# A change to a kernel

A Trainium2 kernel in Tile for eight cores. Each change is traced through the code before it is run; then its result is given, and at the end why.

## The inputs

From the reference program:

~~~python
D_MODEL = 1024
BATCH = 1
SEQ = 512
DEPTH = 1
GRID_W = 64
CTX_LEN = 256
NA_HEADS = 8
NA_HEAD_DIM = 64
NA_WIN_ROWS = 8
NA_WIN_COLS = 16
GDN_HEADS = 4
GDN_HEAD_DIM = 128
GDN_CONV = 5
GDN_CHUNK = 64
D_FF = 2816
N_MOD = 9
ROPE_THETA = 10000.0
LN_EPS = 1e-6
NORM_EPS = 1e-6
DEEPNORM_ALPHA = (2 * DEPTH) ** 0.25
DEEPNORM_BETA = (8 * DEPTH) ** -0.25
NA_W = NA_HEADS * NA_HEAD_DIM
GDN_W = GDN_HEADS * GDN_HEAD_DIM
IN_SIZES = (NA_W, NA_W, NA_W, 3 * GDN_W, GDN_W, 2 * GDN_HEADS, 2 * GDN_HEADS, D_MODEL, D_MODEL)
kernel_name = 'hybrid_natten_gdn_macaron_dit_layer'
_drawn_inputs = setup_float32
def setup_float32(seed: int = 0) -> dict:
    key = jax.random.key(0)
    ks = jax.random.split(key, 22)
    f32 = jnp.float32
    def nrm(k, shape, scale=1.0):
        return jax.random.normal(k, shape, f32) * scale
    n_in = sum(IN_SIZES)
    dt = jnp.exp(jax.random.uniform(ks[14], (DEPTH, 2, GDN_HEADS), f32, math.log(1e-3), math.log(1e-1)))
    return {
        'x': nrm(ks[0], (BATCH, SEQ, D_MODEL)),
        'c': nrm(ks[1], (BATCH, D_MODEL)),
        'ctx': nrm(ks[2], (BATCH, CTX_LEN, D_MODEL)),
        'c_ctx': nrm(ks[3], (D_MODEL,)),
        'w_ada': nrm(ks[4], (DEPTH, D_MODEL, N_MOD * D_MODEL), 0.5 * D_MODEL ** -0.5),
        'b_ada': nrm(ks[5], (DEPTH, N_MOD * D_MODEL), 0.02),
        'ln_g': 1.0 + nrm(ks[6], (DEPTH, 3, D_MODEL), 0.02),
        'ln_b': nrm(ks[7], (DEPTH, 3, D_MODEL), 0.02),
        'ffn1_w_in': nrm(ks[8], (DEPTH, D_MODEL, 2 * D_FF), D_MODEL ** -0.5),
        'ffn1_w_out': nrm(ks[9], (DEPTH, D_FF, D_MODEL), DEEPNORM_BETA * D_FF ** -0.5),
        'w_in': nrm(ks[10], (DEPTH, D_MODEL, n_in), D_MODEL ** -0.5),
        'na_rpb': nrm(ks[11], (DEPTH, NA_HEADS, 2 * NA_WIN_ROWS - 1, 2 * NA_WIN_COLS - 1), 0.1),
        'gdn_conv_w': nrm(ks[12], (DEPTH, GDN_CONV, 3 * GDN_W), GDN_CONV ** -0.5),
        'gdn_a_log': jnp.log(jax.random.uniform(ks[13], (DEPTH, 2, GDN_HEADS), f32, 1.0, 16.0)),
        'gdn_dt_bias': dt + jnp.log(-jnp.expm1(-dt)),
        'gdn_norm_w': 1.0 + nrm(ks[15], (DEPTH, GDN_HEAD_DIM), 0.02),
        'w_pa': nrm(ks[16], (DEPTH, NA_W, D_MODEL), NA_W ** -0.5),
        'w_pb': nrm(ks[17], (DEPTH, GDN_W, D_MODEL), GDN_W ** -0.5),
        'w_o': nrm(ks[18], (DEPTH, D_MODEL, D_MODEL), DEEPNORM_BETA * D_MODEL ** -0.5),
        'ffn2_w_in': nrm(ks[19], (DEPTH, D_MODEL, 2 * D_FF), D_MODEL ** -0.5),
        'ffn2_w_out': nrm(ks[20], (DEPTH, D_FF, D_MODEL), DEEPNORM_BETA * D_FF ** -0.5),
    }
def setup_float32(seed=0):
    import zlib
    import numpy as np
    out = dict(_drawn_inputs(seed))
    spreads = {}
    factors = {'ctx': 5.743,
     'c_ctx': 3.452,
     'b_ada': 7.221,
     'na_rpb': 8.0,
     'gdn_a_log': 5.941,
     'gdn_dt_bias': 3.325,
     'gdn_norm_w': 8.0}
    for name, (base, spread) in spreads.items():
        noise = np.random.default_rng([zlib.crc32(name.encode()), seed]).standard_normal(out[name].shape)
        drawn = base * np.exp(spread * noise) if base else spread * noise
        out[name] = __import__('jax').numpy.asarray(drawn.astype(out[name].dtype))
    for name, factor in factors.items():
        out[name] = (out[name] * factor).astype(out[name].dtype)
    return out
def setup_inputs():
    return {k: jnp.asarray(v).astype(jnp.bfloat16) for k, v in setup_float32(0).items()}
~~~

## The kernel

This version passes the check below. Parts that the changes do not touch are left out, as marked.

~~~python
import math
import numpy as np
import ml_dtypes
import concourse.bass as bass
from concourse import mybir
from concourse.libnrt import (
    PhysicalAddress,
    TRN2_NUM_CORES_PER_NODE as NODE,
    get_dma_mask_from_physical,
    logical_to_physical_core_id,
)
from contextlib import ExitStack
from concourse.kernels.custom_comms.operand import DstId, remote_transfer
BF = mybir.dt.bfloat16
F32 = mybir.dt.float32
A = mybir.AluOpType
AF = mybir.ActivationFunctionType
AX = mybir.AxisListType
GROUPS = [list(range(8))]
D = 1024
ALPHA = 2.0 ** 0.25
# ... lines 22 to 24 left out
def input_shard_spec():
    allc = ("core_a", "core_b", "hbm")
    quad = ("core_b", "hbm")
    return {
        "x": (None, "core_a", None),
        "ctx": (None, "core_a", None),
# ... lines 31 to 36 left out
def _consts():
# ... lines 38 to 45 left out
    before = [i[:, None] < i[None, :], i[:, None] > i[None, :]]
    m = np.zeros((2, 128, 2, 128), np.float32)
    linc = np.zeros((2, 128, 128), np.float32)
# ... lines 49 to 52 left out
        linc[d] = inc
# ... lines 54 to 67 left out
    mk = np.zeros((128, 3, 32), np.float32)
    kb = [0, 8, 24, 32]
    for q in range(4):
        for r in range(8):
            for x in range(16):
# ... lines 73 to 75 left out
                mk[r * 16 + x, (0, 1, 1, 2)[q]] = np.where((wk >= s) & (wk < s + 16), 0.0, NEG)
    parts = [("namask", mk), ("lvl", c.pop("lvl")), ("cossin", c.pop("cossin")), ("permT", c.pop("permT"))]
    c["pack"] = np.concatenate([p.astype(np.float32).reshape(128, -1) for _, p in parts], 1).astype(NPBF)
    del c["identf"]
    pmt = np.zeros((2, 128, 2, 128), np.float32)
    for q in range(2):
        r = np.arange(128)
        pmt[q, r, 0, (r + 64 * q) % 128] = 1.0
        own, other = 32 * q + np.arange(32), 32 - 32 * q + np.arange(32)
        pmt[q, other, 1, np.arange(32)] = 1.0
        pmt[q, 64 + np.arange(64), 1, 32 + np.arange(64)] = 1.0
        pmt[q, own, 1, 96 + np.arange(32)] = 1.0
# ... lines 88 to 93 left out
def kernel(tc, ins, outs, dbg=None):
    nc = tc.nc
    E = mybir.EngineType
    with tc.manual_schedule(engines={E.SP}):
        _body(tc, ins, outs, dbg)
def _body(tc, ins, outs, dbg):
    nc = tc.nc
    V, S, P, T, Y = nc.vector, nc.scalar, nc.gpsimd, nc.tensor, nc.sync
    ds = bass.ds
# ... lines 103 to 109 left out
    def behind(ins_, first):
        tc.add_manual_dep(ins_.ins, first.ins.name, NOSYNC, reason="activation table order")
        return ins_
    with ExitStack() as es:
        sb = es.enter_context(tc.sbuf_pool(name="sb", bufs=1))
        wp = es.enter_context(tc.sbuf_pool(name="wp", bufs=1))
        tp = es.enter_context(tc.sbuf_pool(name="tp", bufs=2))
        ps = es.enter_context(tc.psum_pool(name="ps", bufs=1))
        dr = es.enter_context(tc.tile_pool(name="dr", bufs=1, space=bass.MemoryType.DRAM))
        def tile(shape, dt, name, tag=None):
            return sb.tile(shape, dt, name=name, tag=tag or name)
        def tmp(shape, dt, name, bufs=2):
            return tp.tile(shape, dt, name=name, tag=name, bufs=bufs)
        def mm_ps(shape, dt=F32, name="mm"):
            return ps.tile(shape, dt, name=name, tag="mm", bufs=2)
        def acc_ps(shape, dt=F32, name="acc"):
            return ps.tile(shape, dt, name=name, tag="acc", bufs=3)
        def na_ps(shape, dt=F32, name="na"):
# ... lines 128 to 131 left out
        def yd(dst, src, after=None):
            d_ = Y.dma_start(out=dst, in_=src)
            if after is not None:
                tc.add_manual_dep(d_.ins, after.ins.name, SYNC, reason="keep the queue short before an exchange")
            return d_
        def warm(n, bank=None):
            w_ = (bank or na_ps)([128, 512], F32, "warm")
            for _ in range(n):
                T.matmul(w_[:].rearrange("p (a b) -> p a b", a=4), identb[:], identb[:].unsqueeze(1).to_broadcast([128, 4, 128]), start=True, stop=True)
        nstream = [0]
        def bcast_x(pairs, **kw):
            nstream[0] += 1
            with tc.collective(replica_groups=GROUPS, shared_outs=[d for d, _ in pairs], sems=1, stream=f"b{nstream[0]}") as cc:
# ... lines 145 to 147 left out
                cc.wait_inc(cc.sems[0], inc, acquire=[d for d, _ in pairs])
        def p2p(outs_, sends, own=False):
            nstream[0] += 1
            with tc.collective(replica_groups=GROUPS, shared_outs=outs_, sems=len(sends) + own, stream=f"p{nstream[0]}") as cc:
                cnts = []
                loc = dict(local_sem=cc.sems[len(sends)]) if own else {}
                srcs = {}
                for pi, mk in enumerate(sends):
                    cnt = set()
                    for arm in tc.SwitchCoreId([mybir.EngineType.Pool], n=4 * NODE):
# ... lines 158 to 160 left out
                        for rel, src, dst in mk(r):
                            pp = logical_to_physical_core_id((lg - r + (r ^ rel)) % NODE, arm.node_id_4 & 1, trn_type="TRN2")
                            pa = PhysicalAddress.from_phys(pp)
                            mask = get_dma_mask_from_physical(arm.pa.phys, pp)
                            n += bin(mask).count("1")
                            cc.remote_dma_fused(
                                [
                                    remote_transfer(
                                        dst_ids=[DstId(rid=arm.pa.rid, pnc=pa.pnc)],
# ... lines 170 to 178 left out
                        if own and pi == len(sends) - 1:
# ... lines 180 to 189 left out
        S.dma_start(out=cvec[:, 0:1], in_=ins["c"].rearrange("a p -> p a"))
        S.dma_start(out=cvec[:, 1:2], in_=ins["c_ctx"].rearrange("(p a) -> p a", a=1))
# ... lines 192 to 195 left out
        S.dma_start(out=badar[:], in_=ins["b_ada"][0].rearrange("(b p) -> b p", p=128))
        pid = Y.partition_id()
        par = pid % 2
        hh = pid // 2
        pq = hh % 2
        gidx = par * 4 + hh
        xt = [tile([128, D], BF, f"xt{i}") for i in range(3)]
        for i in range(2):
            yd(xt[i][:], ins["x"][0, ds(pq * 128 if i == 0 else 128 - pq * 128, 128), :])
        yd(wada[:, 0:2048], ins["w_ada"][0, :, 0:2048])
        for i in range(2):
            yd(xt[2][i * 64 : i * 64 + 64, :], ins["ctx"][0, ds(pq * 64 if i == 0 else 64 - pq * 64, 64), :])
        slots = tile([128, 2, 128], BF, "slots")
        yd(slots[:], K["slots"][ds(par, 1)].rearrange("o p a b -> p (o a) b"))
# ... lines 210 to 226 left out
        for i, v in enumerate((EPS, EPS / (ALPHA * ALPHA), -0.5 * math.log(128.0), 0.0, 128 * EPS * 4 * EPS)):
            V.memset(epsb[:, i : i + 1], v)
        FSEG = ((0, 0, 256), (768, 2816, 256), (256, 256, 448), (1024, 2816 + 256, 384), (704, 2816 + 640, 64))
        def ffn_in(name):
            w1 = wp.tile([128, 8, 1408], BF, name=name + "_w1", tag="w1")
            src = ins[name + "_w_in"][0].rearrange("(k p) n -> p k n", p=128)
            qd = (pid % 4) * 704
            def load(segs, after=None):
                for dst, o, n in segs:
                    yd(w1[:, :, dst : dst + n], src[:, :, ds(qd + o, n)], after)
                    after = None
            return w1, load
        def ffn_out(name, after=None):
            w2 = wp.tile([128, 6, D], BF, name=name + "_w2", tag="w2")
            src2 = ins[name + "_w_out"][0]
            yd(w2[:, 0:5, :], src2[0:640, :].rearrange("(k p) n -> p k n", p=128), after)
            yd(w2[64:128, 5, :], src2[640:704, :])
            m_ = P.memset(w2[0:64, 5, :], 0.0)
            if after is not None:
                tc.add_manual_dep(m_.ins, after.ins.name, SYNC, reason="keep the exchanges first on Pool")
            return w2
        def yload(name, shape, dt, src):
            t_ = tile(shape, dt, name)
            yd(t_[:], src)
            return t_
        def ln_rows(i, after=None):
            if i:
                t_ = tile([128, 2, 512], BF, f"lngb{i}", "lngb")
                for q, nm in enumerate(("ln_g", "ln_b")):
                    for h_ in range(2):
                        yd(t_[h_ * 64 : (h_ + 1) * 64, q, :], ins[nm][0, i, h_ * 512 : (h_ + 1) * 512].partition_broadcast(64), after)
                        after = None
                return t_
            t_ = tile([96, 2, D], BF, f"lngb{i}", "lngb")
            yd(t_[:, 0, :], ins["ln_g"][0, i].partition_broadcast(96), after)
            yd(t_[:, 1, :], ins["ln_b"][0, i].partition_broadcast(96))
            return t_
        w1a, load1 = ffn_in("ffn1")
        load1(FSEG[0:1])
        convr = yload("convr", [15, 128], BF, ins["gdn_conv_w"][0].rearrange("j (t n) -> (j t) n", t=3)[:, ds(hh * 128, 128)])
        rpbT = tile([63, 15], BF, "rpbT")
        P.memset(rpbT[:], 0.0)
        yd(rpbT[16:47, :], ins["na_rpb"][0].rearrange("h a b -> b h a")[:, ds(pid, 1), :].rearrange("b h a -> b (h a)"))
        def rsqrt_act(dst, src, eps_col, n, scale=1.0, fold=3):
            i_ = S.activation(dst, src, AF.Ln, bias=epsb[0:n, eps_col : eps_col + 1], scale=scale)
            if "lnexp" in st8:
                behind(i_, st8["lnexp"])
            S.activation(dst, dst, AF.Exp, scale=-0.5, bias=epsb[0:n, fold : fold + 1])
        ec = tile([128, 2], F32, "ec")
        V.tensor_scalar(out=ec[:], in0=cvec[:], scalar1=-80.0, scalar2=None, op0=A.max)
        S.activation(ec[:], ec[:], AF.Exp, scale=-1.0)
        lnmark = [None]
        st8 = {}
        def ln_stats(src_halves, n, eps_col, mid=None):
            st = tmp([128, 2, 6], F32, "st", bufs=3)
            for h_, s_ in enumerate(src_halves):
                V.bn_stats(out=st[0:n, h_, :], in_=s_)
                if mid and h_ == 0:
                    mid()
            mv = tmp([128, 2], F32, "mv", bufs=3)
            lnmark[0] = V.bn_aggr(out=mv[0:n, :], in_=st[0:n, :, :])
            rs = tmp([128, 1], F32, "rstd", bufs=3)
            rsqrt_act(rs[0:n, :], mv[0:n, 1:2], eps_col, n)
            return mv, rs
        modT = tile([128, 72, 2], F32, "modT")
        sts = [ln_stats([xt[0][:, 0:512], xt[0][:, 512:1024]], 128, 0)]
        V.tensor_scalar(out=ec[:], in0=ec[:], scalar1=1.0, scalar2=None, op0=A.add)
        V.reciprocal(ec[:], ec[:])
        sc = tile([128, 2], BF, "sc")
        V.tensor_tensor(out=sc[:], in0=ec[:], in1=cvec[:], op=A.mult)
        def norm0():
            nb = tmp([128, 1], F32, "nb")
            V.tensor_scalar(out=nb[:], in0=sts[0][0][:, 0:1], scalar1=sts[0][1][:, 0:1], scalar2=-1.0, op0=A.mult, op1=A.mult)
            S.activation(xn[0][:], xt[0][:], AF.Identity, scale=sts[0][1][:, 0:1], bias=nb[:, 0:1])
        xn = [tile([128, D], BF, f"xn{i}", ("x230", "x231", "x1")[i]) for i in range(3)]
        sts.append(ln_stats([xt[1][:, 0:512], xt[1][:, 512:1024]], 128, 0, norm0))
        bps = na_ps([128, 72], BF, "bps")
        T.transpose(bps[:], badar[:], identb[0:72, 0:72])
        badaT = tile([128, 72], F32, "badaT")
        def ada_mm(b0, b1, name):
            n = b1 - b0
            p_ = na_ps([128, n, 2], F32, "ada_ps")
            for b in range(b0, b1):
# ... lines 310 to 321 stand in the diff
        ytab = dr.tile([8, 63, 8], BF, name="ytab")
        rsrc = bass.AP(tensor=rpbT[:].tensor, offset=rpbT[:].offset + 7, ap=[list(rpbT[:].ap[0]), [-1, 8], [1, 8]])
        yd(ytab[:].rearrange("r p f -> p r f"), rsrc)
# ... lines 325 to 330 stand in the diff
        normw = yload("normw", [128, 1], BF, ins["gdn_norm_w"].rearrange("a p -> p a"))
        parity = yload("parity", [128, 1], F32, K["parity"][:, ds(par, 1)])
        linc = yload("linc", [128, 128], F32, K["linc"][ds(par, 1)].rearrange("o p b -> p (o b)"))
        dmask = yload("dmask", [128, 2, 128], BF, K["dmask"][ds(par, 1)].rearrange("o p a b -> p (o a) b"))
        pack = yload("pack", [128, 2144], BF, K["pack"][:])
        namask = pack[:, 0:96].rearrange("p (a b) -> p a b", a=3)
        lvl = pack[:, 96:992].rearrange("p (a b) -> p a b", a=7)
        cossin = pack[:, 992:2016].rearrange("p (a b) -> p a b", a=2)
        permT = pack[:, 2016:2144]
        bm = tile([128, 3, 256], BF, "bm")
        for q, sh in enumerate((0, -8, -16)):
            yd(bm[:, q, :], bass.AP(tensor=ytab[:].tensor, offset=(31 + sh) * 8, ap=[[504, 8], [-8, 16], [1, 256]]))
        gb_next = []
        winr = ins["w_in"][0].rearrange("(k p) n -> p k n", p=128)
# ... lines 345 to 351 stand in the diff
        def load_wg(g, h_, after):
            yd(wg[g][:, 4 * h_ : 4 * h_ + 4, :], winr[:, 4 * h_ : 4 * h_ + 4, 3600 + g * 1024 : 4624 + g * 1024], after)
        warm(6)
        V.tensor_copy(badaT[:], bps[:])
        sts.append(ln_stats([xt[2][:, 0:512], xt[2][:, 512:1024]], 128, 0))
# ... lines 357 to 366 stand in the diff
        for k in range(8):
            V.tensor_scalar(out=u0[:, k, 0:256], in0=xps[k][:, 0:256], scalar1=modT[:, 8 + k, 0:1], scalar2=modT[:, k, 0:1], op0=A.mult, op1=A.add)
            S.activation(u0[:, k, 256:384], xps[k][:, 256:384], AF.Identity, scale=modT[:, 8 + k, 1:2], bias=modT[:, k, 1:2])
        identf = tile([128, 128], F32, "identf")
        P.tensor_copy(identf[:], identb[:])
        def mask_bias(after):
            for q in range(3):
                i_ = P.tensor_tensor(
                    out=bm[:, q, :].rearrange("p (w i) -> p w i", i=8),
                    in0=bm[:, q, :].rearrange("p (w i) -> p w i", i=8),
                    in1=namask[:, q, :].unsqueeze(2).to_broadcast([128, 32, 8]),
                    op=A.add,
                )
                tc.add_manual_dep(i_.ins, after.ins.name, SYNC, reason="keep the exchanges first on Pool")
        PCS = ((0, 3), (3, 6), (6, 8))
        PCS2 = ((0, 4), (4, 6), (6, 8))
        def ffn(uk, w1, w2, n, gate_blk, name, sends, mid=None, own=None, pre=None):
            N = 4 * n
            hT = tile([128, 6, N], BF, name + "_hT", tag="hT")
            S.preload_act_table_set(SILU)
            P.memset(hT[0:64, 5, :], 0.0)
            t0_ = 0
            ko = (0, 4, 1, 5, 2, 6, 3, 7) if own else range(8)
            if own:
                t0_ = n
                po = [acc_ps([128, 6, n], F32, "po") for _ in range(2)]
                for g_, o in ((0, 0), (1, 768)):
                    for m in range(6 - g_):
                        c0 = o + m * 128 if m < 5 else 640
                        for k in ko:
                            T.matmul(po[g_][:, m, :], w1[:, k, c0 : c0 + 128], own(k), start=k == 0, stop=k == 7)
                slo = tile([128, 6, n], BF, "slo", "qA")
                S.activation(slo[:, 0:5, :], po[0][:, 0:5, :], AF.Silu)
                S.activation(slo[64:128, 5, :], po[0][0:64, 5, :], AF.Silu)
                V.tensor_tensor(out=hT[64:128, 5, 0:n], in0=slo[64:128, 5, :], in1=po[0][64:128, 5, :], op=A.mult)
# ... lines 402 to 411 stand in the diff
                    S.activation(sl[:], pa[:], AF.Silu)
                    V.tensor_tensor(out=hT[:, m, t0_:N], in0=sl[:], in1=pb[:], op=A.mult)
                else:
                    for k in ko:
                        T.matmul(pa[:], w1[:, k, 640:768], uk(k), start=k == 0, stop=k == 7)
                    sl = tmp([128, R], BF, "ffn_sl")
                    S.activation(sl[64:128, :], pa[0:64, :], AF.Silu)
                    V.tensor_tensor(out=hT[64:128, m, t0_:N], in0=sl[64:128, :], in1=pa[64:128, :], op=A.mult)
                if mid:
                    mid(m)
            S.preload_act_table_set(LNEXP)
            yT = tile([128, 4, 8, n], BF, name + "_yT", tag="yT")
            pyo = []
            r0, r1 = (n, N) if own else (64, 352)
            mine = [(0, 64)] if own else [(0, 64), (352, 384)]
            def own_down(a):
                pyo.append((mm_ps if pre and a else acc_ps)([128, 4, n], F32, "pyo"))
                for k in range(6):
                    for j in range(4):
                        m = (4 * a + j) // 2 + 4 * (j % 2) if own else 4 * a + j
                        o = 0
                        for c0, c1 in mine:
                            T.matmul(
                                pyo[a][:, j, o : o + c1 - c0], w2[:, k, m * 128 : (m + 1) * 128], hT[:, k, c0:c1],
                                start=k == 0 and j == 0 and o == 0, stop=k == 5, skip_group_check=True,
                            )
                            o += c1 - c0
            def own_gate(a):
                if own:
                    for h_ in range(2):
                        m0 = gate_blk + 4 * h_ + 2 * a
                        g_ = modT[:, m0 : m0 + 2, 0:1].to_broadcast([128, 2, n])
                        V.tensor_tensor(out=yT[:, 0, 4 * a + h_ : 4 * a + 4 : 2, :], in0=pyo[a][:, h_::2, :], in1=g_, op=A.mult)
                else:
                    for t0, t1, e in ((0, 64, 0), (64, 96, 1)):
                        g_ = modT[:, gate_blk + 4 * a : gate_blk + 4 * a + 4, e : e + 1].to_broadcast([128, 4, t1 - t0])
                        V.tensor_tensor(out=yT[:, 0, 4 * a : 4 * a + 4, t0:t1], in0=pyo[a][:, :, t0:t1], in1=g_, op=A.mult)
            if pre:
                pre()
            own_down(0)
            for j in range(8):
                m = j if n > 64 else j // 2 + 4 * (j % 2)
                py = (mm_ps if j % 2 else na_ps)([128, r1 - r0], F32, "py")
                for k in range(6):
                    T.matmul(py[:], w2[:, k, m * 128 : (m + 1) * 128], hT[:, k, r0:r1], start=k == 0, stop=k == 5)
                for c0, c1, t0, t1, e in ((0, 192, 0, 64, 0), (192, 288, 64, 96, 1)) if not own else ((0, R, 0, n, 0),):
                    src = py[:, c0:c1].rearrange("p (s t) -> p s t", t=t1 - t0)
                    s0 = 1
                    g_ = modT[:, gate_blk + m, e : e + 1]
                    if j % 2:
                        V.tensor_scalar(out=yT[:, s0:, j, t0:t1], in0=src, scalar1=g_, scalar2=None, op0=A.mult)
                    else:
# ... lines 464 to 469 stand in the diff
            own_down(1)
            own_gate(1)
            return yT, rT
        def residual_start(xres_, n):
            hold["z"] = z = [acc_ps([96, 512], F32, "z") for _ in range(2)]
            for h_ in range(2):
                T.matmul(z[h_][0:n, :], identb[0:n, 0:n], xres_[0:n, h_ * 512 : (h_ + 1) * 512], start=True, stop=False, skip_group_check=True)
        def residual(n, parts):
            pcs = PCS if len(parts) > 1 else ((0, 8),)
            z = hold["z"]
            todo = [(p_, k) for p_ in parts[:1] for k in range(8)] + [(p_, k) for a, b in pcs for p_ in parts[1:] for k in range(a, b)]
            if parts[1:]:
                todo = todo[:4] + todo[8:26] + todo[4:8] + todo[26:]
            last = {}
            for i_, (p_, k) in enumerate(todo):
                last[k // 4] = i_
            for i_, (p_, k) in enumerate(todo):
                mk_ = T.matmul(
                    z[k // 4][0:n, (k % 4) * 128 : (k % 4 + 1) * 128],
                    p_(k),
                    identb[:],
                    start=False,
                    stop=last[k // 4] == i_,
                    skip_group_check=True,
                )
                if i_ == 17:
                    hold["zm"] = mk_
            return [z[0][0:n, :], z[1][0:n, :]]
        def post_ln(z, n, dst, done=None, first=None):
            mv, rs = ln_stats(z, n, 1)
            if first:
                first(mv)
            gb = gb_next.pop()
            zn = tile([96, D], BF, "zn", "sha")
            nb = tmp([128, 1], F32, "nb")
            h0, h1 = slice(0, 512), slice(512, 1024)
            V.scalar_tensor_tensor(out=zn[0:n, h0], in0=z[0], scalar=mv[0:n, 0:1], in1=gb[0:n, 0, h0], op0=A.subtract, op1=A.mult)
            V.tensor_scalar(out=nb[0:n, :], in0=mv[0:n, 0:1], scalar1=rs[0:n, 0:1], scalar2=-1.0, op0=A.mult, op1=A.mult)
            S.activation(zn[0:n, h1], z[1], AF.Identity, scale=rs[0:n, 0:1], bias=nb[0:n, 0:1])
            V.scalar_tensor_tensor(out=dst[0:n, h0], in0=zn[0:n, h0], scalar=rs[0:n, 0:1], in1=gb[0:n, 1, h0], op0=A.mult, op1=A.add)
            if done:
                done(0)
            V.tensor_tensor(out=zn[0:n, h1], in0=zn[0:n, h1], in1=gb[0:n, 0, h1], op=A.mult)
            V.tensor_tensor(out=dst[0:n, h1], in0=zn[0:n, h1], in1=gb[0:n, 1, h1], op=A.add)
            if done:
                done(1)
        def mod_T(xsrc, n, blk, uT_out):
            halves = [xsrc[0:n, 0:512], xsrc[0:n, 512:1024]]
            mv, rs = ln_stats(halves, n, 0)
            xm = tile([96, D], BF, "xm", "shb")
            for h_ in range(2):
                hs = slice(h_ * 512, h_ * 512 + 512)
                V.tensor_scalar(out=xm[0:n, hs], in0=halves[h_], scalar1=mv[0:n, 0:1], scalar2=rs[0:n, 0:1], op0=A.subtract, op1=A.mult)
            for h_ in range(2):
                warm(2)
                pss = [(na_ps if h_ else mm_ps)([128, 2, n], BF, f"t_ps{q}") for q in "vs"]
                for k in range(4):
                    T.transpose(pss[k % 2][:, k // 2, :], xm[0:n, (4 * h_ + k) * 128 : (4 * h_ + k + 1) * 128], identb[0:n, 0:n])
                for k in range(4):
                    kk = 4 * h_ + k
# ... lines 530 to 536 stand in the diff
        def residual2(xs_, parts):
            nz = 2 if parts[1:] else 1
            w = 512 // nz
            z = []
            todo = [(p_, c) for p_ in parts[:1] for c in range(4)] + [(p_, c) for a, b in PCS2 for p_ in parts[1:] for c in range(a // 2, b // 2)]
            if parts[1:]:
                todo = todo[:2] + todo[4:10] + todo[10:13] + todo[2:4] + todo[13:]
            last = {c * 128 // w: i_ for i_, (p_, c) in enumerate(todo)}
            for i_, (p_, c) in enumerate(todo):
                q = c * 128 // w
                if q == len(z):
                    z.append(acc_ps([128, w], F32, "z"))
                    for j_, (l_, r_) in enumerate(xs_):
                        T.matmul(z[q][:], l_, r_[:, q * w : (q + 1) * w], start=j_ == 0, stop=False, skip_group_check=True)
                o = c * 128 - q * w
                T.matmul(z[q][:, o : o + 128], p_(c), identb[:], start=False, stop=i_ == last[q], skip_group_check=True)
            return z
        def ln_stats2(srcs, eps_col):
            st = tmp([128, 2, 6], F32, "st", bufs=3)
            for i_, src in enumerate(srcs):
                V.bn_stats(out=st[:, i_, :], in_=src)
            mv = tmp([128, 2], F32, "mv", bufs=3)
            lnmark[0] = V.bn_aggr(out=mv[:], in_=st[:, 0 : len(srcs), :])
            pm = acc_ps([128, 3], F32, "pm")
            T.matmul(pm[:, 0:1], st8["dif"][:], mv[:, 0:1], start=True, stop=True)
            T.matmul(pm[:, 1:3], st8["avgf"][:], mv[:], start=True, stop=True)
            m2 = tmp([128, 3], F32, "m2")
            V.tensor_tensor(out=m2[:], in0=pm[:], in1=st8["epsr"][:, eps_col, :], op=A.add)
            rs = tmp([128, 1], F32, "rstd", bufs=3)
            i_ = S.activation(rs[:], m2[:, 0:1], AF.Ln, scale=m2[:, 0:1], bias=m2[:, 2:3])
            S.activation(rs[:], rs[:], AF.Exp, scale=-0.5, bias=epsb[:, 3:4])
            return m2, rs
        def post_ln2(z, dst, done=None):
            m2, rs = ln_stats2([z_[:] for z_ in z], 1)
            gb = gb_next.pop()
            zn = tile([128, 512], BF, "zn", "sha")
            for i_, z_ in enumerate(z):
                cs_ = slice(i_ * 512 // len(z), (i_ + 1) * 512 // len(z))
                V.scalar_tensor_tensor(out=zn[:, cs_], in0=z_[:], scalar=m2[:, 1:2], in1=gb[:, 0, cs_], op0=A.subtract, op1=A.mult)
            n = 1 if done is None else 2
            for q in range(n):
                cs_ = slice(q * 512 // n, (q + 1) * 512 // n)
                V.scalar_tensor_tensor(out=dst[:, cs_], in0=zn[:, cs_], scalar=rs[:, 0:1], in1=gb[:, 1, cs_], op0=A.mult, op1=A.add)
                if done:
                    done(q)
        def mod_T2(xsrc, blk, uT_out):
            m2, rs = ln_stats2([xsrc[:]], 0)
            xm = tile([128, 512], BF, "xm", "shb")
            V.tensor_scalar(out=xm[:], in0=xsrc[:], scalar1=m2[:, 1:2], scalar2=rs[:, 0:1], op0=A.subtract, op1=A.mult)
            warm(6)
            pss = [mm_ps([128, 2, 128], BF, "t_psv"), na_ps([128, 2, 128], BF, "t_pss")]
            for c in range(4):
                T.transpose(pss[c % 2][:, c // 2, :], xm[:, c * 128 : (c + 1) * 128], identb[:])
            for c in range(4):
                for h_ in range(2):
                    k = c + 4 * h_
                    t_ps = pss[c % 2][:, c // 2, h_ * 64 : (h_ + 1) * 64]
                    s_, b_ = modT[:, blk + 8 + k, 0:1], modT[:, blk + k, 0:1]
                    if c % 2 == 0 or c == 3 and h_ == 0:
                        V.tensor_scalar(out=uT_out[:, 2 * c + h_, :], in0=t_ps, scalar1=s_, scalar2=b_, op0=A.mult, op1=A.add)
                    else:
                        S.activation(uT_out[:, 2 * c + h_, :], t_ps, AF.Identity, scale=s_, bias=b_)
        def sends1(yT, rT, a, b):
            slot = lambda r, d: 1 if d == 1 else 2 + ((r ^ d) & 1)
            return lambda r: [(d, yT[:, slot(r, d), a:b, :], rT[:, d - 1, a:b, :]) for d in (1, 2, 3)]
        def sends2(yT, rT, a, b):
            return lambda r: [(d, yT[:, d, a:b, :], rT[:, d - 1, a:b, :]) for d in (1, 2, 3)]
        nea = tile([128, 1], F32, "nea")
        wabp = tile([128, 8, 16], BF, "wabp")
        hold = {}
        diag = tile([128, 15, 128], BF, "diag")
        def mid1(m):
            if m == 0:
                cps = acc_ps([128, 15], BF, "cps")
                T.transpose(cps[:], convr[:], identb[0:15, 0:15])
                convc = tile([128, 15], F32, "convc")
                V.tensor_copy(convc[:], cps[:])
                for q in range(15):
# ... lines 615 to 630 stand in the diff
        S.activation(nea[:], alog[:, 0:1], AF.Exp)
        V.tensor_scalar(out=nea[:], in0=nea[:], scalar1=-1.0, scalar2=None, op0=A.mult)
        for f in range(2):
            V.tensor_copy(
                wabp[:, :, f * 8 : f * 8 + 8].rearrange("p k (h d) -> p k h d", h=4),
                wab[:, :, f * 8 : f * 8 + 8].rearrange("p k (d h) -> p k h d", d=2),
            )
        z = residual(96, [lambda k: yT[:, 0, k, :]] + [(lambda k, d=d: rT[:, d, k, :]) for d in range(3)])
        warm(24)
        x1 = tile([96, D], BF, "x1")
        load_wg(0, 0, hold["zm"])
        load_wg(0, 1, None)
        load_wg(1, 0, None)
        post_ln(z, 96, x1)
        dump("x1", x1[:])
        u2 = tile([128, 2, 8, 96], BF, "u2", "u")
        mod_T(x1, 96, 24, u2[:, 0])
        p2p([u2[:, 1, q : q + 4, :] for q in (0, 4)], [lambda r, q=q: [(1, u2[:, 0, q : q + 4, :], u2[:, 1, q : q + 4, :])] for q in (0, 4)], True)
        dump("u2", u2[:])
        warm(3)
        abp = na_ps([16, 96], F32, "abp")
        for k in range(8):
            T.matmul(abp[:], wabp[:, k, :], u2[:, 0, k, :], start=k == 0, stop=k == 7)
        abs_ = tile([16, 2, 96], BF, "abs")
        V.tensor_copy(abs_[:, 0, :], abp[:])
        V.tensor_tensor(out=abs_[:, 1, :], in0=abp[:], in1=abs_[:, 0, :], op=A.subtract)
        abl = tile([2, 2, 512], BF, "abl")
        abc = tile([2, 2, 256], BF, "abc")
        bcast_x(
            [(d_[:].rearrange("p e (r t) -> p e r t", r=8), abs_[:, :, t0:t1]) for d_, t0, t1 in ((abl, 0, 64), (abc, 64, 96))],
            rearrange="R (f S) e t -> S f e R t",
        )
        sg = tile([128, 2, 8, 64], BF, "sg")
        def gate(g):
            gp = na_ps([128, 8, 64], F32, "gp")
            for m in range(8):
                for k in range(8):
                    mk_ = T.matmul(gp[:, m, :], wg[g][:, k, m * 128 : (m + 1) * 128], u2[:, 0, k, 0:64], start=k == 0, stop=k == 7)
                if m == 5:
                    load_wg(1, 1, mk_)
            return lambda: S.activation(sg[:, g], gp[:], AF.Tanh, scale=0.5)
        gate0 = gate(0)
        recv = {}
        snda = wp.tile([128, 3, 8, 192], BF, name="snda", tag="w2")
        def pj(t, j, eng, bank=mm_ps):
            pp = bank([128, 192], F32, "pp")
            for k in range(8):
                T.matmul(
                    pp[:].rearrange("p (a b) -> p a b", a=2), wq[:, k, t * 512 + j * 128 : t * 512 + (j + 1) * 128], u2[:, :, k, :], start=k == 0, stop=k == 7
                )
            src = pp[:].unsqueeze(1).to_broadcast([128, 2, 192])
            dst = snda[:, t, 2 * j : 2 * j + 2, :]
            return V.tensor_copy(dst, src) if eng == 0 else S.activation(dst, src, AF.Copy)
        def a2a(t):
            rcv = tile([128, 8, 192], BF, f"rcv{t}", ("yT", "hT", "rT")[t])
            bcast_x([(rcv[:], snda[:, t])], rearrange="R p S f -> S p R f")
            recv[t] = rcv
        for j in range(4):
            pj(1, j, j % 2)
        a2a(1)
        gps = na_ps([128, 6, 2], F32, "gps")
# ... lines 692 to 696 left out
        V.tensor_scalar(out=sx[:, 0, :], in0=gps[:, :, 0], scalar1=alog[:, 1:2], scalar2=None, op0=A.add)
        V.tensor_scalar(out=sx[:, 1, :], in0=gps[:, :, 1], scalar1=-1.0, scalar2=None, op0=A.mult)
        sabs = tile([128, 2, 6], F32, "sabs")
        V.tensor_scalar(out=sabs[:], in0=sx[:], scalar1=-1.0, scalar2=None, op0=A.mult)
        wq_mark = V.tensor_tensor(out=sabs[:], in0=sabs[:], in1=sx[:], op=A.min)
        load_wq(2, wq_mark)
# ... lines 703 to 710 left out
        V.tensor_scalar(out=ser[:], in0=sabs[:], scalar1=-0.25, scalar2=1.0 / 3.0, op0=A.mult, op1=A.add)
        V.tensor_tensor(out=ser[:], in0=ser[:], in1=sabs[:], op=A.mult)
# ... lines 713 to 715 left out
        V.tensor_scalar(out=small[:], in0=sabs[:], scalar1=2.0 ** -6, scalar2=None, op0=A.is_lt)
        V.copy_predicated(w1p[:], small[:], ser[:])
        sp = tile([128, 2, 6], F32, "sp")
        V.scalar_tensor_tensor(out=sp[:], in0=sx[:], scalar=0.0, in1=w1p[:], op0=A.max, op1=A.add)
        gg = tile([128, 6], F32, "gg")
        V.tensor_scalar(out=gg[:], in0=sp[:, 0, :], scalar1=nea[:, 0:1], scalar2=None, op0=A.mult)
        pj(0, 1, 1)
        pj(0, 2, 1, acc_ps)
        flat4 = lambda t_: t_.rearrange("p a b -> p (a b)")
        cs = lambda c: slice(c * 128, (c + 1) * 128)
        def conv(t, res):
# ... lines 727 to 746 left out
            for lo, n, src in parts:
                cp = na_ps([128, 512], F32, "cp")
# ... lines 749 to 762 left out
        def rope(s_, name, res, eng=None):
            h_ = tile([128, 512], BF, name)
            res["h"] = h_
            pr_ = na_ps([128, 512], F32, "pr_")
# ... lines 767 to 774 left out
        def run_all(g_):
            for _ in g_:
# ... lines 777 to 785 left out
        def decay(lo, hi, col):
            n = hi - lo
            rb = acc_ps([128, 4, 128], F32, "rb")
# ... lines 789 to 798 left out
        Gps = na_ps([128, 2, 6], F32, "Gps")
# ... lines 800 to 805 left out
        V.tensor_tensor(out=R1[:], in0=G[:, 0, :], in1=sp[:, 1, :], op=A.subtract)
        nG = tile([128, 6], F32, "nG")
        V.tensor_scalar(out=nG[:], in0=G[:, 0, :], scalar1=-1.0, scalar2=None, op0=A.mult)
        ev = tile([128, 4, 6], F32, "ev")
        V.tensor_tensor(out=ev[:, 0, :], in0=G[:, 1, :], in1=G[:, 0, :], op=A.subtract)
        V.tensor_copy(ev[:, 1, :], G[:, 1, :])
        V.tensor_copy(ev[:, 2, :], R1[:])
        V.tensor_scalar(out=ev[:, 3, :], in0=sp[:, 1, :], scalar1=-1.0, scalar2=-math.log(2.0), op0=A.mult, op1=A.add)
# ... lines 814 to 829 left out
        for _ in gk:
# ... lines 831 to 834 left out
        V.tensor_scalar(out=ebw, in0=ebw, scalar1=-1.0, scalar2=None, op0=A.mult)
        kTl = rr_["h"]
        ssk = acc_ps([128, 6], F32, "ssk")
# ... lines 838 to 840 left out
        kk = {}
        for lo, hi in ((4, 6), (0, 4)):
            kk[lo] = na_ps([128, 4, 128], F32, "kk")
            for c in range(lo, hi):
                T.matmul(kk[lo][:, c - lo, :], kch(c), kch(c), start=True, stop=True)
        for _ in gr:
# ... lines 847 to 850 left out
        V.tensor_scalar(out=ssc[:], in0=ssk[:], scalar1=4 * EPS, scalar2=None, op0=A.add)
# ... lines 852 to 854 left out
        V.tensor_scalar(out=rk2n[:], in0=rk2[:], scalar1=-1.0, scalar2=None, op0=A.mult)
# ... lines 856 to 866 left out
        for lo, hi in ((4, 6), (0, 4)):
            for c in range(lo, hi):
                V.scalar_tensor_tensor(out=NT[:, c, :], in0=kk[lo][:, c - lo, :], scalar=rk2n[:, c : c + 1], in1=E1[:, c, :], op0=A.mult, op1=A.mult)
                if c % 2:
                    V.tensor_tensor(out=N0[:, c - 1 : c + 1, :], in0=NT[:, c - 1 : c + 1, :], in1=lvl[:, 0:1, :].to_broadcast([128, 2, 128]), op=A.mult)
        V.tensor_tensor(out=etail, in0=rk2[:], in1=etail, op=A.mult)
# ... lines 873 to 882 left out
        def na_prep():
# ... lines 884 to 886 left out
            kv = tile([128, 2, 64, 8], BF, "kvA", "xres")
# ... lines 888 to 899 left out
            na["pe"] = tile([128, 4, 512], BF, "pe", "yT")
# ... lines 901 to 903 left out
        def na_vn(g0):
            idx = list(range(g0, min(g0 + 4, len(starts) + 2)))
            vp = na_ps([128, 4, 128], BF, "vp")
# ... lines 907 to 917 left out
        def na_stage(q, st_):
            pe, pts = na["pe"][:, q, :], na["pts"][:, q % 2]
            if st_ == 0:
                sc_ = na_ps([128, 512], F32, "sc_")
# ... lines 922 to 926 left out
                V.reduce_max(out=mx[:], in_=sc_[:], axis=AX.X)
# ... lines 928 to 934 left out
            elif st_ == 1:
                V.reciprocal(nst[q][:], nst[q][:])
                V.tensor_scalar(out=pe, in0=pe, scalar1=nst[q][:, 0:1], scalar2=None, op0=A.mult)
            elif st_ == 2:
                pt = na_ps([128, 4, 128], BF, "pt")
# ... lines 940 to 942 left out
            else:
                op2 = na_ps([128, 128], F32, "op2")
# ... lines 945 to 958 left out
        def moved(t_, f, l):
            b = 1 << l
            v = t_[:, f].rearrange("p c (k two b) -> p (c k) two b", two=2, b=b)
            return v[:, :, ds(apars[f], 1), :]
        def xp_step(l, g):
            xp = mm_ps([128, 2, 128], F32, "xp")
# ... lines 965 to 978 left out
        def tp_first(g):
            Tp = acc_ps([128, 2, 2, 128], F32, "Tp")
# ... lines 981 to 1004 left out
        def load_merge(after):
# ... lines 1006 to 1008 left out
            yd(st8["wz"], winr[:, :, 3072:3584], after)
            for i_, nm in enumerate(("w_pa", "w_pb")):
                yd(st8["wpab"][:, i_], ins[nm][0].rearrange("(k p) n -> p k n", p=128))
            wo_ = wp.tile([128, 8, D], BF, name="wo", tag="wg0")
            st8["wo"] = wo_
            yd(wo_[:], ins["w_o"][0].rearrange("(k p) n -> p k n", p=128))
# ... lines 1015 to 1018 left out
        def gate_g(g):
            gp = acc_ps([128, 8, 64], F32, "gp")
# ... lines 1021 to 1027 left out
        def gate_z():
            zp = acc_ps([128, 4, 64], F32, "zp")
# ... lines 1030 to 1040 left out
        V.tensor_scalar(out=ry[:].bitcast(I32), in0=ssc[:].bitcast(I32), scalar1=1, scalar2=None, op0=A.logical_shift_right)
        V.tensor_scalar(out=ry[:].bitcast(I32), in0=ry[:].bitcast(I32), scalar1=-1.0, scalar2=float(0x5F3759DF), op0=A.mult, op1=A.add)
        for _ in range(3):
# ... lines 1044 to 1049 left out
        def kn_mm():
            st8["kn"] = kn = na_ps([128, 6, 128], BF, "kn")
# ... lines 1052 to 1057 left out
        def vn_mm():
            st8["vn"] = vn = na_ps([128, 6, 128], BF, "vn")
# ... lines 1060 to 1063 left out
        def filler_q():
# ... lines 1065 to 1069 left out
            rbC = na_ps([128, 4, 128], F32, "rbC")
# ... lines 1071 to 1078 left out
            qk = na_ps([128, 4, 128], F32, "qk")
# ... lines 1080 to 1090 left out
            ssq = na_ps([1, 512], F32, "ssq")
# ... lines 1092 to 1096 left out
            bcast_x([(ssq_r[:], ssq_s[:].rearrange("p (s t) -> p s t", s=8))], rearrange="R p S f -> S p R f")
# ... lines 1098 to 1132 left out
        spA = acc_ps([128, 4, 128], F32, "spA")
        spB = acc_ps([128, 128], F32, "spB")
# ... lines 1135 to 1137 left out
        def up_mm(g):
            up = mm_ps([128, 2, 256], F32, "up")
# ... lines 1140 to 1142 left out
        def ap_mm(lo, hi):
            ap_ = mm_ps([128, 4, 128], F32, "ap_")
# ... lines 1145 to 1148 left out
        def scan_src(s_):
            cr = cregs[order[s_]]
            T.matmul(slot_(s_), flat(kt)[:, ds(cr * 128, 128)], flat(uw)[:, ds(cr * 256, 128)], start=s_ in (0, 4), stop=True, skip_group_check=True)
        def scan_step(s_):
            dst = Sb[:] if s_ == 0 else S_all[:, s_ - 1, :]
            if s_ > 0:
                prev = Sb[:] if s_ == 1 else S_all[:, s_ - 2, :]
                T.matmul(slot_(s_), flat(AT)[:, ds(cregs[order[s_]] * 128, 128)], prev, start=False, stop=True, skip_group_check=True)
            V.tensor_copy(dst, slot_(s_))
        def na_rest():
            yield
            for q, st_ in ((2, 0), (0, 1), (2, 4), (1, 1), (0, 2), (3, 0), (2, 1), (0, 5), (3, 4)):
                if st_ == 0:
                    na_sc(q)
                elif st_ == 4:
                    na_exp(q)
                elif st_ == 5:
# ... lines 1166 to 1172 left out
        def fillx(n, lanes=1):
            for _ in range(n):
# ... lines 1175 to 1214 left out
        with tc.high_priority():
            wps = mm_ps([128, 512], F32, "wps")
            for c in range(4):
                T.matmul(wps[:, cs(c)], uw[:, c, 128:256], aT[:, c, :], start=True, stop=True)
            op_ = mm_ps([128, 512], F32, "op_")
# ... lines 1220 to 1224 left out
        with tc.high_priority():
            for c in range(4):
                T.matmul(op_[:, cs(c)], flat(S_all[:])[:, ds(cregs["l", c] * 128, 128)], Qp[:, cs(c)], start=False, stop=True, skip_group_check=True)
# ... lines 1228 to 1230 left out
        bcast_x([(ob_r[:], ob_s[:].rearrange("p (s t) -> p s t", s=8))], rearrange="R p S f -> S p R f")
# ... lines 1232 to 1241 left out
        V.tensor_tensor(out=ob[:], in0=ob_r[:, 0::2, :], in1=ob_r[:, 1::2, :], op=A.add)
# ... lines 1243 to 1246 left out
        warm(2, acc_ps)
        obq = tile([128, 4, 64], BF, "obq")
        V.tensor_tensor(out=obq[:], in0=ob[:], in1=ob[:], op=A.mult)
        na_do(3, 2)
        na_do(2, 3)
        warm(1, acc_ps)
        oss = mm_ps([128, 256], F32, "oss")
        T.matmul(oss[:], onesb[:], obq[:].rearrange("p a b -> p (a b)"), start=True, stop=False)
        T.matmul(oss[:].rearrange("p (a b) -> p a b", a=4), qeps[:], st8["ssq"][:, 0::2, :], start=False, stop=True)
        V.scalar_tensor_tensor(out=zs[:], in0=zs[:], scalar=1.0, in1=st8["zp"][:], op0=A.add, op1=A.mult)
# ... lines 1257 to 1259 left out
        bcast_x([(oa_r[:], na["oa_s"][:])], rearrange="R p S f -> S p R f")
        V.tensor_scalar(out=zs[:], in0=zs[:], scalar1=normw[:, 0:1], scalar2=0.5, op0=A.mult, op1=A.mult)
        orr = tile([128, 256], F32, "orr", "sh1")
        rsqrt_act(orr[:], oss[:], 4, 128, scale=1.0 / 128.0)
        V.tensor_tensor(out=ob[:], in0=ob[:], in1=zs[:], op=A.mult)
        obg = tile([128, 4, 64], BF, "obg")
        V.tensor_tensor(out=obg[:].rearrange("p a b -> p (a b)"), in0=ob[:].rearrange("p a b -> p (a b)"), in1=orr[:], op=A.mult)
        warm(5, acc_ps)
        ybp = mm_ps([128, 8, 64], F32, "ybp")
# ... lines 1269 to 1286 left out
        V.tensor_tensor(out=oa[:], in0=oa_r[:, 0::2, :], in1=oa_r[:, 1::2, :], op=A.add)
        yb = tile([128, 8, 64], BF, "yb", "sha")
        V.tensor_tensor(out=yb[:], in0=ybp[:], in1=sg[:, 1], op=A.mult)
        ym = tile([128, 8, 64], BF, "ym", "qA")
        for h_ in range(2):
            hm = slice(4 * h_, 4 * h_ + 4)
            yap = mm_ps([128, 4, 64], F32, "yap")
# ... lines 1294 to 1302 left out
        y2p = [acc_ps([128, 4, 64], F32, "y2p") for _ in range(2)]
# ... lines 1304 to 1311 left out
        for h_ in range(2):
            V.tensor_tensor(out=y2[:, :, h_, :], in0=y2p[h_][:], in1=modT[:, 40 + 4 * h_ : 44 + 4 * h_, 0:1].to_broadcast([128, 4, 64]), op=A.mult)
# ... lines 1314 to 1330 left out
        tc.add_manual_dep(pm_.ins, lnmark[0].ins.name, SYNC, reason="keep the exchanges first on Pool")
        w2b = st8["w2b"]
        yT2, rT2 = ffn(lambda k: u3[:, 1:4, 2 * (k % 4) + k // 4, :], w1b, w2b, 64, 64, "f2", sends2, own=lambda k: u3[:, 0, 2 * (k % 4) + k // 4, :])
# ... lines 1334 to 1340 left out
        with tc.collective(replica_groups=GROUPS, shared_outs=[frs[:]], sems=3, stream=f"g{nstream[0]}") as cc:
            def done(q):
                fr_ = frs[:, q]
                for arm in tc.SwitchCoreId([mybir.EngineType.Pool], n=4 * NODE):
# ... lines 1345 to 1347 left out
                    pa = PhysicalAddress.from_phys(pp)
                    if r:
                        mask = get_dma_mask_from_physical(arm.pa.phys, pp)
                        cc.remote_dma_fused(
                            [
                                remote_transfer(
                                    dst_ids=[DstId(rid=arm.pa.rid, pnc=pa.pnc)],
# ... lines 1355 to 1364 left out
                    else:
                        n = 0
                        for j in range(1, 8):
                            pq_ = logical_to_physical_core_id((lg + j) % NODE, arm.node_id_4 & 1, trn_type="TRN2")
                            n += bin(get_dma_mask_from_physical(pq_, arm.pa.phys)).count("1")
# ... lines 1370 to 1380 left out
~~~

## The check

Each version is built for the chip and then run in the instruction-level simulator with its race detector on. The run must end, and the outputs must be finite and agree with the reference within bounds. A version can fail by a data race, a semaphore race, a deadlock, NaN or inf, wrong values, a read of memory that it has not written, or a refusal by the build. The simulator fills memory that was never written with NaN and refuses most reads of bytes that still belong to an earlier tile. Tile gives a tile its slot at its first write; tiles of one tag take their slots in the order in which the code first writes them, while other ready work may be reordered; a deadlock over slots is found when the kernel is built. The race detector takes semaphore waits and drains, with what follows from them, as order. Queue order serves between TensorE's matmuls and transposes, except in the row-tile case below; on another engine it does not order a compute instruction's write after an earlier compute instruction's read, whatever the distance. It also counts as data races, when nothing orders them, two engines on one PSUM bank and 32-partition quadrant, reads included; two matmuls from different row tiles of one tiling mode into one bank and quadrant; and two Pool instructions in which different Q7 cores both read or both write the same 16 partitions, the cores being counted from each operand's start partition. A wait on an engine's compute instruction covers its earlier compute instructions. Most reads of SBUF or PSUM bytes last written under another tensor's name are refused, padding included.

## Change 1, to the kernel above

~~~diff
--- before.py
+++ after.py
@@ -310,12 +310,12 @@
                 T.matmul(p_[:, b - b0, :], wada[:, b * 128 : (b + 1) * 128], sc[:], start=True, stop=True)
             s_ = tile([128, n * 2], F32, name + "_s")
             mk_ = V.tensor_copy(s_[:], p_[:].rearrange("p a b -> p (a b)"))
-            r_ = tile([128, 8, n * 2], F32, name + "_r", "yT" if n > 16 else None)
+            r_ = tile([128, 8, n * 2], F32, name + "_r", "rT" if n > 16 else None)
             bcast_x([(r_[:], s_[:])], repeat="R p f -> S p R f")
             return r_, mk_
         def ada_fin(b0, b1, r_, badaT):
             m_ = modT[:, b0:b1, :]
-            V.reduce_sum(out=m_.rearrange("p a b -> p (a b)"), in_=r_[:].rearrange("p r f -> p f r"), axis=AX.X)
+            V.reduce_sum(out=m_.rearrange("p a b -> p (a b)"), in_=r_.rearrange("p r f -> p f r"), axis=AX.X)
             V.tensor_tensor(out=m_, in0=m_, in1=badaT[:, b0:b1].unsqueeze(2).to_broadcast([128, b1 - b0, 2]), op=A.add)
         r0_, a0_mark = ada_mm(0, 16, "ada0")
         load1(FSEG[1:5], a0_mark)
@@ -325,6 +325,9 @@
         yd(wada[:, 2048:5632], ins["w_ada"][0, :, 2048:5632])
         yd(wada[:, 5632:9216], ins["w_ada"][0, :, 5632:9216])
         w2a = ffn_out("ffn1")
+        xres = tile([96, D], BF, "xres")
+        yd(xres[0:64, :], ins["x"][0, ds((pid % 4) * 64, 64), :])
+        yd(xres[64:96, :], ins["ctx"][0, ds((pid % 4) * 32, 32), :])
         alog = tile([128, 2], BF, "alog")
         yd(alog[:, 0:1], ins["gdn_a_log"][0].rearrange("a b -> (a b)")[ds(gidx, 1)].partition_broadcast(128))
         yd(alog[:, 1:2], ins["gdn_dt_bias"][0].rearrange("a b -> (a b)")[ds(gidx, 1)].partition_broadcast(128))
@@ -345,7 +348,6 @@
         wq = wp.tile([128, 8, 1536], BF, name="wq", tag="wq")
         wab = wp.tile([128, 8, 16], BF, name="wab", tag="wab")
         yd(wab[:], winr[:, :, 3584:3600])
-        xres = tile([96, D], BF, "xres")
         def load_wq(t, after):
             yd(wq[:, :, t * 512 : (t + 1) * 512], winr[:, :, ds(1536 - par * 1536 + t * 512, 512)], after)
         wg = [wp.tile([128, 8, D], BF, name=f"wg{g}", tag=f"wg{g}") for g in range(2)]
@@ -357,10 +359,10 @@
         for j in (1, 2):
             mv, rs = sts[j]
             V.tensor_scalar(out=xn[j][:], in0=xt[j][:], scalar1=mv[:, 0:1], scalar2=rs[:, 0:1], op0=A.subtract, op1=A.mult)
-        ada_fin(0, 16, r0_, badaT)
+        ada_fin(0, 16, r0_[:], badaT)
         V.tensor_scalar(out=modT[:, 8:16, :], in0=modT[:, 8:16, :], scalar1=1.0, scalar2=None, op0=A.add)
         u0 = tile([128, 8, 384], BF, "u0", "u")
-        xps = [(mm_ps if k < 2 else acc_ps if k < 5 else na_ps)([128, 384], BF, "xt_ps") for k in range(8)]
+        xps = [(mm_ps if k < 2 else na_ps if k < 5 else acc_ps)([128, 384], BF, "xt_ps") for k in range(8)]
         for i in range(3):
             for k in range(8):
                 T.transpose(xps[k][:, i * 128 : (i + 1) * 128], xn[i][:, k * 128 : (k + 1) * 128], (slots[:, 0, :], identb[:], slots[:, 1, :])[i])
@@ -402,10 +404,19 @@
                 V.tensor_tensor(out=hT[:, 0:5, 0:n], in0=slo[:, 0:5, :], in1=po[1][:, 0:5, :], op=A.mult)
             R = N - t0_
             for m in range(6):
-                pa = mm_ps([128, R], F32, "pa")
+                if own or m > 1:
+                    pa = mm_ps([128, R], F32, "pa")
+                elif m == 0:
+                    pas = [mm_ps([128, R], F32, "pa") for _ in range(2)]
+                    for k in ko:
+                        for q in range(2):
+                            T.matmul(pas[q][:], w1[:, k, q * 128 : (q + 1) * 128], uk(k), start=k == 0, stop=k == 7)
                 if m < 5:
                     pb = na_ps([128, R], F32, "pb")
-                    for p_, o in ((pa, 0), (pb, 768)):
+                    if not own and m < 2:
+                        pa = pas[m]
+                    todo = ((pa, 0), (pb, 768)) if own or m > 1 else ((pb, 768),)
+                    for p_, o in todo:
                         for k in ko:
                             T.matmul(p_[:], w1[:, k, o + m * 128 : o + (m + 1) * 128], uk(k), start=k == 0, stop=k == 7)
                     sl = tmp([128, R], BF, "ffn_sl")
@@ -464,6 +475,8 @@
                         S.activation(yT[:, s0:, j, t0:t1], src, AF.Copy, scale=g_)
                 if j == 0:
                     own_gate(0)
+                if mid and j in (0, 2):
+                    mid(6 + j // 2)
             rT = tile([128, 3, 8, n], BF, name + "_rT", tag="rT")
             pcs = PCS if n > 64 else PCS2
             p2p([rT[:, :, a:b, :] for a, b in pcs], [sends(yT, rT, a, b) for a, b in pcs], True)
@@ -530,7 +543,7 @@
                     t_ps = pss[k % 2][:, k // 2, :]
                     for t0, t1, e in ((0, 64, 0), (64, 96, 1))[: 2 if n > 64 else 1]:
                         s_, b_ = modT[:, blk + 8 + kk, e : e + 1], modT[:, blk + kk, e : e + 1]
-                        if k % 2 == 0 or k % 4 == 3 and e:
+                        if k % 2 == 0 or kk == 7 and e:
                             V.tensor_scalar(out=uT_out[:, kk, t0:t1], in0=t_ps[:, t0:t1], scalar1=s_, scalar2=b_, op0=A.mult, op1=A.add)
                         else:
                             S.activation(uT_out[:, kk, t0:t1], t_ps[:, t0:t1], AF.Identity, scale=s_, bias=b_)
@@ -615,16 +628,18 @@
                     P.tensor_scalar(out=diag[:, q, :], in0=identb[:], scalar1=convc[:, q : q + 1], scalar2=None, op0=A.mult)
             if m == 2:
                 hold["r1"], hold["mk"] = ada_mm(16, 72, "ada1")
-                yd(xres[0:64, :], ins["x"][0, ds((pid % 4) * 64, 64), :], hold["mk"])
-                yd(xres[64:96, :], ins["ctx"][0, ds((pid % 4) * 32, 32), :])
-                load_wq(1, None)
+                load_wq(1, hold["mk"])
                 load_wq(0, None)
                 gb_next.append(ln_rows(0))
             if m == 4:
-                ada_fin(16, 72, hold["r1"], badaT)
+                ada_fin(16, 24, hold["r1"][:, :, 0:16], badaT)
+                V.tensor_scalar(out=modT[:, 16:24, :], in0=modT[:, 16:24, :], scalar1=0.5 / ALPHA, scalar2=None, op0=A.mult)
+            if m == 6:
+                ada_fin(24, 72, hold["r1"][:, :, 16:112], badaT)
+            if m == 7:
                 for b0 in (32, 56):
                     hold["fin"] = V.tensor_scalar(out=modT[:, b0 : b0 + 8, :], in0=modT[:, b0 : b0 + 8, :], scalar1=1.0, scalar2=None, op0=A.add)
-                for b0, f in ((16, 0.5 / ALPHA), (40, 1.0 / ALPHA), (64, 0.5 / ALPHA)):
+                for b0, f in ((40, 1.0 / ALPHA), (64, 0.5 / ALPHA)):
                     V.tensor_scalar(out=modT[:, b0 : b0 + 8, :], in0=modT[:, b0 : b0 + 8, :], scalar1=f, scalar2=None, op0=A.mult)
         yT, rT = ffn(lambda k: u0[:, k, :], w1a, w2a, 96, 16, "f1", sends1, mid1, pre=lambda: residual_start(xres, 96))
         mask_bias(hold["fin"])
~~~

### Trace

1. The diff in order.
 - `ada_mm`: the large receive tile (n = 56) moves from tag `yT` to tag `rT`. `ada_fin` takes an access pattern instead of a tile.
 - The `xres` tile and its two SP loads move up behind `ffn_out("ffn1")`; the old declaration goes.
 - `ada_fin(0, 16, r0_[:], badaT)`. `xps` swaps the `na` and `acc` banks for k = 2..7.
 - `ffn`: without `own`, gate blocks 0 and 1 go into two `mm` banks in one interleaved loop. `mid(6)` and `mid(7)` are called at j = 0 and 2.
 - `mod_T`: one evacuation (kk = 3, e = 1) moves from V to S.
 - `mid1`: the `xres` loads are gone, `load_wq(1)` takes the wait on `hold["mk"]`, and the modulation finish is split over m = 4, 6, 7.

2. Tag `rT`. `ada1_r` is [128, 8, 112] F32, 8·112·4 = 3584 bytes. `f1_rT` is [128, 3, 8, 96] BF, 3·8·96·2 = 4608 bytes, so the slot does not grow. `yT` keeps its 6144 bytes from `f1_yT`. Question: can `f1_rT` reach the slot before `ada1_r` is read? Its readers are `ada_fin(16, 24, ...)` at m = 4 and `ada_fin(24, 72, ...)` at `mid(6)`, traced at j = 0. `rT = tile(...)` and its `p2p` come after the j loop, so both reads are traced before `f1_rT` is written.

3. Both `ada1_r` and `f1_rT` are written by peers. Question: can a peer write `f1_rT` here while V still reduces `ada1_r`? `f1_rT` is in `shared_outs` of its `tc.collective`, the construct that publishes the output. The printed code reuses slots for received data in this way elsewhere: `u2[:, 1]`, a `p2p` output, sits on tag `u` after `u0`, and `rcv1` on `hT` after the FFN's hT. The lines of `p2p` are partly left out; nothing printed exempts a reused slot. The bytes read from `f1_rT` are all sent: d = 1..3, and PCS covers 0..8 with 96 tokens, so no bytes of `ada1_r` are read under the new name.

4. With `yT` freed, `f1_yT` may be written before `ada_fin(24, 72)`. `f1_yT` no longer shares bytes with `ada1_r`, so this needs no order. Its gate reads `modT[:, 16 + m, ...]`, which `mid1(4)` finishes: reduce, bias add, and `scalar1=0.5 / ALPHA`. All stand before `own_gate` in the trace, and Tile tracks RAW on `modT`.

5. Shapes of the split. In `ada1_r` column (b − 16)·2 + e holds block b. Columns 0:16 are blocks 16..23; `out` is 8·2 = 16 wide. Columns 16:112 are 96 wide; blocks 24..71 give 48·2 = 96. `hold["r1"][:, :, 0:16]` is an access pattern [128, 8, 16], rearranged to [p, 16, 8] and reduced over the eight ranks on X, as before. `r0_[:]` gives [128, 8, 32] against `modT[:, 0:16, :]`, 32 wide.

6. Is any scale lost or applied twice? Before: +1 on 32 and 56, factors on 16, 40, 64. Now 16 at m = 4; +1 on 32 and 56 and factors on 40 and 64 at m = 7. `mid` is called with 0..5 from the m loop, then j = 0 gives 6 and j = 2 gives 7, each once. `hold["fin"]` is set at 7, ahead of `mask_bias(hold["fin"])`. The second `ffn` passes no `mid`, so the guard skips. Values agree.

7. `xres`. The new writes are `yd(xres[0:64, :], ...)` and `yd(xres[64:96, :], ...)`, with the same sources, `pid % 4` offsets and shapes. All 96 rows are written before `residual_start(xres, 96)`, whose semaphore Tile places. The later user of the tag, `kvA`, is first written afterwards. The removed wait on `hold["mk"]` was for queue length; it moves to `load_wq(1, hold["mk"])`. Can SP stall in a ring? `hold["mk"]` is a copy out of `ada_ps`, which needs `wada`, queued on SP earlier. `xres` itself waits on nothing. No cycle.

8. `xps`. Eight tiles are live at once, since i is the outer loop: k = 0, 1 in `mm`, 2..4 in `na`, 5..7 in `acc`. Counts before were 2, 3 and 3; after, 2, 3 and 3, so the depth of each tag suffices equally. Earlier `na` tiles are `bps`, the ada0 `ada_ps` and `warm`. `bps` frees at `V.tensor_copy(badaT[:], bps[:])`, which does not depend on `xps`; `ada_ps` frees at its copy to `s_`. PE can wait at k = 2 but those V instructions do not wait on it. Closed by that copy's position ahead of the transposes.

9. The interleaved loop. `pas` holds two tiles of [128, 384] F32, 1536 bytes, one bank each, filling `mm` with bufs = 2. Trip k = 0: q = 0 and q = 1 each start; k = 3 accumulates in both; k = 7 stops both. The Trainium skill says on its PSUM page that two open groups conflict only when they share a bank and quadrant; here the banks differ. Columns are q·128..q·128+128, the old `o + m * 128` for m = 0 and 1, inside the first FSEG load (0..256).

10. Use of `pas`. m = 0: `pa = pas[0]`, `todo` is only `pb`. m = 1: `pa = pas[1]`, again only `pb`. m = 2: a fresh `mm` tile takes the slot of `pas[0]`, whose reader, the m = 0 Silu, is traced earlier. m = 5 takes `pa` from `mm_ps` since m > 1. With `own`, every m allocates and `todo` has both pairs. No name is unbound. PE waiting in m = 0 for the `pb` columns (768..1024) waits on `load1(FSEG[1:5], a0_mark)`, whose mark is an earlier V copy.

11. PSUM in the j loop: `z` takes two `acc` and `pyo[0]` the third; `own_down(1)` uses `mm`. `mid(6)` and `mid(7)` allocate no PSUM. V stalling at `mid(4)` on the ada1 exchange stalls later V evacuations, but that exchange started at `mid(2)` from `s_`, which needs none of them, on any core.

12. `mod_T`: in the h_ = 0 pass, k = 3, e = 1 now takes the S branch with `modT[:, blk + 11, 1:2]` as scale; `scale·x + bias` is the same arithmetic. V still reads that odd bank for kk = 7. The Trainium skill's PSUM page makes two engines on one bank and quadrant an error; Tile serializes same-bank pairs within a tensor, so the remaining pair is ordered.

13. Weighing. The riskiest new access is the peers' write of `f1_rT` over `ada1_r`. It is closed by `mid(6)` standing in the j loop before the `p2p` whose `shared_outs` names `rT`; only its left-out lines are unseen. No fault found in banks, shapes, scales or SP order. The forecast is that the version passes.

Verdict before the run: it passes the check (chance of passing: 87 in 100).

### Result

The version passed the check.

## Why change 1 passed

A near version deadlocked:

~~~text
concourse.bass_interp.DeadlockException: Deadlock detected!
Tile avgf_8617 (needed by I-8618, InstTensorTensor from kernel.py::1288) is waiting for a slot of tag 'linc' of pool 'sb' (bufs=1); all of that tag's slots are held by linc_236.
Tile f1_yT_539 (needed by I-602, InstTensorTensor from kernel.py::459) is waiting for a slot of tag 'yT' of pool 'sb' (bufs=1); all of that tag's slots are held by ada1_r_470.
Tile py_646 (needed by I-647, InstMatmult from kernel.py::467) is waiting for a slot of tag 'mm' of pool 'ps' (bufs=2); all of that tag's slots are held by py_606, py_628.
[cut]
~~~

From that version to this one:

~~~diff
--- before.py
+++ after.py
@@ -311,5 +311,5 @@
             s_ = tile([128, n * 2], F32, name + "_s")
             mk_ = V.tensor_copy(s_[:], p_[:].rearrange("p a b -> p (a b)"))
-            r_ = tile([128, 8, n * 2], F32, name + "_r", "yT" if n > 16 else None)
+            r_ = tile([128, 8, n * 2], F32, name + "_r", "rT" if n > 16 else None)
             bcast_x([(r_[:], s_[:])], repeat="R p f -> S p R f")
             return r_, mk_
~~~

The weakest place is the receive tile of the second modulation exchange. Its last read moved from `m == 4` to `mid(6)`, that is `ada_fin(24, 72, hold["r1"][:, :, 16:112], badaT)`, called inside the j loop after the gating of j = 0 and `own_gate(0)`. Those gating instructions are the first writes of `f1_yT`, tag `yT`, bufs=1.

What keeps it right is `"rT" if n > 16 else None`: `f1_rT` is made and received into only after the j loop, so every read of `ada1_r` is traced before its slot is wanted again.

The near version kept `"yT"`. Its message says `f1_yT_539` waits for a slot held by `ada1_r_470`. The gate writes are traced before the reduction whose read would free that slot. The build did not place that reduction ahead of them, so they could not start. The `py` and `pyo` banks then stay unread: `py_646` waits on `py_606, py_628`, held in tag `mm`. The `avgf_8617` line is likely a consequence further on. The build finds this, so no program exists.

The split of `ada_fin` is also needed: blocks 16 to 23, the gate's scales, are finished at `m == 4`, before the first gate write.

On a chip. No chip run of this version is shown, and a pass in the simulator leaves that open.

The trace in hindsight. The forecast was right. Steps 2 and 4 decide it: the reads of `ada1_r` precede `f1_rT`, and `f1_yT` no longer shares its slot. Step 4 saw the freed tag without naming the cycle that the old tag would give.

Step 9 holds: `ko` is `range(8)` here, so the starts at k = 0 and the stops at k = 7 are as it says. Step 12 slips in "V still reads that odd bank for kk = 7": kk = 7 belongs to the h_ = 1 pass, whose `pss` tiles come from `na_ps`, while those of h_ = 0 come from `mm_ps`. After the change only S reads the odd bank of the h_ = 0 pass; the shared bank is the odd one of h_ = 1, where V and S are still ordered by Tile.

Step 3 rested on left-out lines of `p2p`; the clean race-detector run settles that doubt for the checker. Steps 8 and 11 on slot waits are settled too, since the build found no cycle.

To carry over. When the last read of a bufs=1 tile is moved later, find the next tile of its tag and check that its first write is not traced before that read; if it is, and the build cannot place the read ahead of that write, one cure is to move the tile to a tag whose next user comes after.
